# Rework of the QKV and rotary stage, the early w_o loads and the attention output product

A Trainium2 kernel in Tile, reviewed for correctness before it was run.

## The reference

~~~python
import jax, jax.numpy as jnp
from jax import lax
import numpy as np
D_MODEL = 1024
BATCH = 1
SEQ = 512
DEPTH = 2
DEC_BATCH = 1
DEC_SEQ = 512
PAST_LEN = 128
N_MIXERS = 2
N_FGROUPS = 8
F_GROUP = D_MODEL // N_FGROUPS
HEAD_DIM = 128
N_HEADS = D_MODEL // HEAD_DIM
N_KV_HEADS = 2
KV_GROUP = N_HEADS // N_KV_HEADS
QKV_DIM = (N_HEADS + 2 * N_KV_HEADS) * HEAD_DIM
AXIS_DIM = HEAD_DIM // 2
ROPE_THETA = 10000.0
GRID_W = 64
Q_BLOCK = 128
D_FF = 4 * D_MODEL
EPS = 1e-6
kernel_name = "fourier_gqa_axial_hybrid_encoder"
def rms_norm(x, g):
    x32 = x.astype(jnp.float32)
    y = x32 * lax.rsqrt(jnp.mean(x32 * x32, axis=-1, keepdims=True) + EPS)
    return (y * g.astype(jnp.float32)).astype(x.dtype)
def fourier_mix(h, w_out):
    B, S, _ = h.shape
    hg = h.astype(jnp.float32).reshape(B, S, N_FGROUPS, F_GROUP)
    f = jnp.fft.fft2(hg, axes=(1, 3), norm="ortho").real
    f = f.reshape(B, S, D_MODEL).astype(h.dtype)
    return f @ w_out
def axial_angles(S):
    rows = S // GRID_W
    row = jnp.repeat(jnp.arange(rows, dtype=jnp.float32), GRID_W)
    col = jnp.tile(jnp.arange(GRID_W, dtype=jnp.float32), rows)
    inv = ROPE_THETA ** (-jnp.arange(0, AXIS_DIM, 2, dtype=jnp.float32) / AXIS_DIM)
    return row[:, None] * inv[None, :], col[:, None] * inv[None, :]
def rope_1d(x, ang):
    c = jnp.cos(ang)[:, None, :]
    s = jnp.sin(ang)[:, None, :]
    x1, x2 = jnp.split(x, 2, axis=-1)
    return jnp.concatenate([x1 * c - x2 * s, x2 * c + x1 * s], axis=-1)
def axial_rope(x, ang_row, ang_col):
    x32 = x.astype(jnp.float32)
    xr, xc = jnp.split(x32, 2, axis=-1)
    return jnp.concatenate([rope_1d(xr, ang_row), rope_1d(xc, ang_col)], axis=-1)
def gqa_attention(h, w_qkv, q_gain, k_gain, w_o):
    B, S, _ = h.shape
    qkv = h @ w_qkv
    q = qkv[..., : N_HEADS * HEAD_DIM].reshape(B, S, N_HEADS, HEAD_DIM)
    k = qkv[..., N_HEADS * HEAD_DIM:(N_HEADS + N_KV_HEADS) * HEAD_DIM].reshape(B, S, N_KV_HEADS, HEAD_DIM)
    v = qkv[..., (N_HEADS + N_KV_HEADS) * HEAD_DIM:].reshape(B, S, N_KV_HEADS, HEAD_DIM)
    q = rms_norm(q, q_gain)
    k = rms_norm(k, k_gain)
    ang_row, ang_col = axial_angles(S)
    q = axial_rope(q, ang_row, ang_col) * (HEAD_DIM ** -0.5)
    k = axial_rope(k, ang_row, ang_col)
    n_blk = S // Q_BLOCK
    qb = q.reshape(B, n_blk, Q_BLOCK, N_KV_HEADS, KV_GROUP, HEAD_DIM).transpose(1, 0, 2, 3, 4, 5)
    def one_block(q_blk):
        s = jnp.einsum("bqkgd,bskd->bkgqs", q_blk, k)
        p = jax.nn.softmax(s, axis=-1)
        return jnp.einsum("bkgqs,bskd->bqkgd", p.astype(v.dtype), v)
    o = lax.map(one_block, qb)
    o = o.transpose(1, 0, 2, 3, 4, 5).reshape(B, S, N_HEADS * HEAD_DIM).astype(h.dtype)
    return o @ w_o
def sq_relu_mlp(h, w_up, w_down):
    a = jnp.maximum(h @ w_up, 0)
    return (a * a) @ w_down
def trunk(x, fourier_norm, fourier_w_out, attn_norm, attn_w_qkv, attn_q_norm, attn_k_norm,
          attn_w_o, mlp_norm, mlp_w_up, mlp_w_down, final_norm):
    for i in range(DEPTH):
        j = i // N_MIXERS
        if i % N_MIXERS == 0:
            x = x + fourier_mix(rms_norm(x, fourier_norm[j]), fourier_w_out[j])
        else:
            x = x + gqa_attention(rms_norm(x, attn_norm[j]), attn_w_qkv[j], attn_q_norm[j],
                                  attn_k_norm[j], attn_w_o[j])
        x = x + sq_relu_mlp(rms_norm(x, mlp_norm[i]), mlp_w_up[i], mlp_w_down[i])
    return rms_norm(x, final_norm)
def setup_inputs(seed: int = 0) -> dict:
    key = jax.random.key(seed)
    ks = jax.random.split(key, 16)
    n_a = (DEPTH + N_MIXERS - 1) // N_MIXERS
    n_b = DEPTH // N_MIXERS
    f32 = jnp.float32
    def w(k, shape, fan_in):
        return jax.random.normal(k, shape, f32) * (fan_in ** -0.5)
    def gain(k, shape):
        return 1.0 + 0.02 * jax.random.normal(k, shape, f32)
    return {
        "x_prompt": jax.random.normal(ks[0], (BATCH, SEQ, D_MODEL), f32),
        "x_sample": jax.random.normal(ks[1], (DEC_BATCH, DEC_SEQ, D_MODEL), f32),
        "fourier_norm": gain(ks[2], (n_a, D_MODEL)),
        "fourier_w_out": w(ks[3], (n_a, D_MODEL, D_MODEL), D_MODEL),
        "attn_norm": gain(ks[4], (n_b, D_MODEL)),
        "attn_w_qkv": w(ks[5], (n_b, D_MODEL, QKV_DIM), D_MODEL),
        "attn_q_norm": gain(ks[6], (n_b, HEAD_DIM)),
        "attn_k_norm": gain(ks[7], (n_b, HEAD_DIM)),
        "attn_w_o": w(ks[8], (n_b, N_HEADS * HEAD_DIM, D_MODEL), N_HEADS * HEAD_DIM),
        "mlp_norm": gain(ks[9], (DEPTH, D_MODEL)),
        "mlp_w_up": w(ks[10], (DEPTH, D_MODEL, D_FF), D_MODEL),
        "mlp_w_down": w(ks[11], (DEPTH, D_FF, D_MODEL), D_FF),
        "final_norm": gain(ks[12], (D_MODEL,)),
    }
def reference(x_prompt, x_sample, fourier_norm, fourier_w_out, attn_norm, attn_w_qkv, attn_q_norm,
              attn_k_norm, attn_w_o, mlp_norm, mlp_w_up, mlp_w_down, final_norm):
    y_prompt = trunk(x_prompt, fourier_norm, fourier_w_out, attn_norm, attn_w_qkv, attn_q_norm,
                     attn_k_norm, attn_w_o, mlp_norm, mlp_w_up, mlp_w_down, final_norm)
    y_sample = trunk(x_sample, fourier_norm, fourier_w_out, attn_norm, attn_w_qkv, attn_q_norm,
                     attn_k_norm, attn_w_o, mlp_norm, mlp_w_up, mlp_w_down, final_norm)
    return (y_prompt, y_sample)
_drawn_inputs = setup_inputs
def setup_inputs(seed=0):
    import zlib
    import numpy as np
    out = dict(_drawn_inputs(seed))
    spreads = {}
    factors = {'fourier_norm': 4.252,
     'attn_norm': 8.0,
     'attn_q_norm': 8.0,
     'attn_k_norm': 8.0,
     'final_norm': 2.895}
    for name, (base, spread) in spreads.items():
        noise = np.random.default_rng([zlib.crc32(name.encode()), seed]).standard_normal(out[name].shape)
        drawn = base * np.exp(spread * noise) if base else spread * noise
        out[name] = __import__('jax').numpy.asarray(drawn.astype(out[name].dtype))
    for name, factor in factors.items():
        out[name] = (out[name] * factor).astype(out[name].dtype)
    return out
~~~

## The kernel before

This version passed the check below.

Parts that the change does not touch are left out, as marked.

~~~python
import math
from contextlib import nullcontext
import numpy as np
import concourse.bass as bass
import concourse.tile as tile
from concourse import mybir
from concourse._compat import with_exitstack
from concourse.masks import make_identity
F32 = mybir.dt.float32
F32R = mybir.dt.float32r
BF16 = mybir.dt.bfloat16
AF = mybir.ActivationFunctionType
ALU = mybir.AluOpType
AX = mybir.AxisListType
P = 128
D = 1024
S = 512
NSEQ = 2
NT = S // P
KC = D // P
DFF = 4096
NF = DFF // P
NH = 8
NKV = 2
HD = 128
EPS = 1e-6
GRID_W = 64
ROPE_THETA = 10000.0
NP = NF // 2
AHEAD = 8
PLAIN = 2
ROW, SUM = ("b11", "b21"), ("b22", "t1", "t2", "t3", "t4")
GROUPS = ((0, 4), (4, 4), (8, 4), (12, 4)), ((2, 4), (6, 4), (10, 2), (12, 4))
# ... lines 34 to 36 left out
def trunk_kernel(ctx, tc, x_in, xt_in, y_out, dcos, dsin, feat, rope, gfour, gcol, grow, gfin,
# ... lines 38 to 40 left out
    cons = ctx.enter_context(tc.tile_pool(name="cons", bufs=1))
    rawp = ctx.enter_context(tc.tile_pool(name="rawp", bufs=5))
    wp = ctx.enter_context(tc.tile_pool(name="wp", bufs=4))
    act = ctx.enter_context(tc.tile_pool(name="act", bufs=38))
    tmp = ctx.enter_context(tc.tile_pool(name="tmp", bufs=8))
    sm = ctx.enter_context(tc.tile_pool(name="sm", bufs=24))
    psp = ctx.enter_context(tc.tile_pool(name="psp", bufs=8, space=bass.MemoryType.PSUM))
    drm = ctx.enter_context(tc.tile_pool(name="drm", bufs=1, space=bass.MemoryType.DRAM))
# ... lines 49 to 52 left out
    def slot(shape, dt):
        return act.tile(shape, dt, tag="u4", name=nm("u"))
    def tm(shape=(P, 512), dt=F32):
        return tmp.tile(list(shape), dt, tag="t2", name=nm("t"))
    def small(n=4):
        return sm.tile([P, n], F32, tag="s", name=nm("s"), padded_shape=[P, 8])
    def ps():
        return psp.tile([P, 512], F32, tag="ps", name=nm("ps"))
    def f32(ap):
        return ap.bitcast(F32)
    def mm3(out, lh, ll, rh, rl, first, last):
        nc.tensor.matmul(out, lh, rh, start=first, stop=False)
        nc.tensor.matmul(out, lh, rl, start=False, stop=False)
        nc.tensor.matmul(out, ll, rh, start=False, stop=last)
    def split(dst_hi, dst_lo, src, eng=nc.vector):
        nc.scalar.copy(dst_hi, src)
        eng.tensor_sub(dst_lo, src, f32(dst_hi))
    def split_scaled(dst_hi, dst_lo, src, scale):
        nc.scalar.activation(dst_hi, src, AF.Copy, scale=scale)
        nc.vector.scalar_tensor_tensor(dst_lo, src, scale, f32(dst_hi), ALU.mult, ALU.subtract)
    def load_raw(src, shape=(P, 1024)):
        raw = rawp.tile(list(shape), F32, tag="raw", name=nm("raw"))
        nc.sync.dma_start(raw, src)
        return raw
    def own():
        w = wp.tile([P, 2, 1024], F32R, tag="w", name=nm("w"))
        return w[:, 0], w[:, 1]
    def narrow():
        w = slot([P, 2, 512], F32R)
        return w[:, 0], w[:, 1]
    def halves(raw, n=512, home=own):
        hi, lo = home()
        split(hi[:, : 2 * n], lo[:, : 2 * n], raw)
        return [(hi[:, i * n : (i + 1) * n], lo[:, i * n : (i + 1) * n]) for i in range(2)]
    def lent():
        return slot([P, 1024], F32R), slot([P, 1024], F32R)
    def load_w(src, eng=nc.vector, parts=1, home=own):
        raw = load_raw(src)
        w = home()
# ... lines 92 to 95 left out
    def sumsq(xt, out):
        junk = tm((P, 1024), BF16)
        nc.scalar.activation(junk, xt, AF.Square, accum_out=out)
    def rsqrt(out, ss, n, inv, room=None):
        for step in rsqrt_steps(out, ss, n, inv, room=room):
            step()
    def rsqrt_steps(out, ss, n, inv, more=EPS, room=None):
        v, r = small(n)[:, :n], small(n)[:, :n]
        s, t = (small(n)[:, :n], small(n)[:, :n]) if room is None else (room[:, :n], room[:, n : 2 * n])
# ... lines 105 to 118 left out
    def xt(q, fo):
        return xs[q, fo // 2][:, fo % 2]
    def square(q, fo, n=512, alone=False, first=0):
        if fo == first:
            acc[q] = tm()
# ... lines 124 to 127 left out
        elif fo != first:
            nc.gpsimd.tensor_add(acc[q][:, :n], acc[q][:, :n], s[:, :n])
    def sums(q, n=NT):
        o = ps()
        parts = [acc[q]] + ([apart.pop(q)] if q in apart else [])
# ... lines 133 to 136 left out
        return o[:, 0 : 2 * n : 2], o[:, 64:]
    def spread(r, n=NT):
        o, rows = ps()[:, : n * P], tm()
        for t in range(n):
# ... lines 141 to 147 left out
    park = drm.tile([NSEQ, 4, P, 2, 512], F32, name="park")
    def put_away(q, i):
        nc.sync.dma_start(park[q, i], xs[q, i])
    class Blocks:
        def __init__(self, g0):
            self.g0, self.f, self.r, self.rows, self.b = g0, {}, {}, {}, {}
        def gain(self, q, fo):
            if (q, fo // 2) not in self.f:
                self.f[q, fo // 2] = slot([P, 2, 512], F32)
# ... lines 157 to 167 left out
        def put(self, name, f):
            h = slot([P, 2, 512], F32R), slot([P, 2, 512], F32R)
            split(h[0], h[1], f)
            self.b.setdefault(name, []).append(h)
        def first(self, i):
            self.norm(0, i)
            h = slot([P, 2, 512], F32R), slot([P, 2, 512], F32R)
            nc.scalar.copy(h[0], self.f[0, i])
            self.b.setdefault("b11" if i < 2 else "b21", []).append(h)
        def first_lo(self, i):
            h = self.b["b11" if i < 2 else "b21"][i % 2]
            nc.vector.tensor_sub(h[1], self.f[0, i], f32(h[0]))
# ... lines 180 to 235 left out
    def table(src, n):
        raw = rawp.tile([P, n], F32, tag="raw", name=nm("raw"))
# ... lines 238 to 244 left out
    def begin():
# ... lines 246 to 254 left out
        gc = cons.tile([P, 4 * KC], F32, name="gc")
# ... lines 256 to 260 left out
    mask = cons.tile([P, 1], F32, name="mask")
    nc.vector.memset(mask, 1.0)
    nc.vector.memset(mask[0:1, :], 0.0)
    ones = cons.tile([P, 2], F32, name="ones")
    nc.vector.memset(ones, 1.0)
    ident = cons.tile([P, P], F32, name="ident")
# ... lines 267 to 290 left out
    class Front:
# ... lines 292 to 296 left out
        def squares(self, i):
            sumsq(xa[self.q, 2 * self.c + i], self.ss[:, i : i + 1])
        def gain(self, i):
            self.xg[i] = slot([P, D], F32)
            nc.vector.tensor_mul(self.xg[i], xa[self.q, 2 * self.c + i], gr)
# ... lines 302 to 310 left out
        def chain(self, a, b):
            for step in self.steps[a:b]:
                step()
            if b == 7 and self.c == 0:
                self.rm = small(1)
                nc.vector.tensor_mul(self.rm[:, :1], self.r[:, 1:2], mask)
        def scale(self, some=slice(0, 2)):
            for x in (self.m[0], self.p[0])[some]:
                nc.scalar.activation(x, x, AF.Copy, scale=self.r[:, 0:1])
        def combine(self):
            (p1, p2), (m1, m2), r, w = self.p, self.m, self.r, 8
            stt = nc.vector.scalar_tensor_tensor
            n32 = sm.tile([P, 16], F32, tag="n32", name=nm("n32"), bufs=2)
            n = sm.tile([P, 2, 16], F32R, tag="ny", name=nm("ny"), bufs=4)
# ... lines 325 to 426 left out
    class Fold:
        def __init__(self, j):
            self.j = j
            a = rawp.tile([P, D], F32, tag="raw", name=nm("raw")) if j < 3 else slot([P, D], F32)
# ... lines 431 to 445 left out
    class FoldNyq:
        def __init__(self):
            self.w = slot([P, D], F32R)[0:72]
            nc.gpsimd.memset(f32(self.w), 0.0)
            self.d = drm.tile([2, 8, D], F32, name="nyq")
# ... lines 451 to 453 left out
        def combine(self):
# ... lines 455 to 459 left out
            for r, i in ((0, 0), (32, 1), (64, 0)):
                nc.sync.dma_start(f32(self.w[r : r + 8]), self.d[i])
    def outs(q, fos, ws, c0, n, extra=None):
        o = [ps()[:, :n] for _ in fos]
        def lhs(w, fo):
# ... lines 465 to 497 left out
    ET = mybir.EngineType
    with tc.manual_schedule(engines={ET.PE, ET.Activation, ET.DVE, ET.Pool, ET.SP}):
# ... lines 500 to 662 left out
        for fo in range(KC - 2, KC):
            gain1(fo)
    def project(q, fo, ws, parts, n=512):
        o, fs, x = ps(), slice(fo * P, (fo + 1) * P), xt(q, fo)
        for k in range(len(parts)):
# ... lines 668 to 670 left out
    spill = [{op: [drm.tile([n, P, 512], F32, name=f"spill_{l}_{op}_{g}") for g, (_, n) in enumerate(GROUPS[l])]
              for op in ROW + SUM} for l in range(2)]
    plain = [drm.tile([P, 2, 512], F32, name=f"plain_{f}") for f in range(2 * PLAIN)]
    def product(o, w, h, first=True):
        n = len(h)
        for k in range(n):
# ... lines 677 to 680 left out
    def first_product(l, blocks, rows, ahead):
# ... lines 682 to 689 left out
        class Pair:
# ... lines 691 to 694 left out
            def split_row(self):
                self.row = halves(self.raw)
            def first(self):
                self.t = slot([P, 2, 512], F32)
                self.o = ps()
# ... lines 700 to 708 left out
            def sums_13(self):
                raw, r1 = self.raw, self.r1
                a11, a21, a22 = raw[:, :512], r1[:, :512], r1[:, 512:]
                self.s = rawp.tile([P, 1024], F32, tag="raw", name=nm("raw"))
# ... lines 713 to 724 left out
            def split_4(self):
                h = slot([P, 2, 512], F32R)
                self.s4 = h[:, 0], h[:, 1]
                split(*self.s4, self.x4)
            def rest(self, nxt, fill=iter(())):
                ob, oc, od = ps(), ps(), ps()
                u2, u3, t = tm(), tm(), self.t
# ... lines 732 to 764 left out
                return t[:, 1], t[:, 0], v, u3
            def out(self, b11, b12, b21, b22, eng=nc.gpsimd, queue=nc.sync):
                p = self.p
                if l and p < PLAIN:
# ... lines 769 to 813 left out
        ahead = ahead()
        def early(ahead):
            pairs[-1].first()
            pairs[-1].second()
# ... lines 818 to 838 left out
    def second_product(l, blocks, rows, late=lambda: None, ready=lambda m: None):
# ... lines 840 to 871 left out
        def sums_raw(m, g, n):
# ... lines 873 to 875 left out
            s = rawp.tile([P, 2, n * P], F32, tag="raw", name=nm("raw"))
# ... lines 877 to 879 left out
        class Row:
# ... lines 881 to 885 left out
            def split(self):
                self.w = rows_early.pop(self.m, None) or halves(self.raw, self.n * P, (own, narrow)[self.n == 2])
            def first(self):
                self.o = ps()
                assert held["b11"] == self.g
# ... lines 891 to 896 left out
        class Sums:
# ... lines 898 to 917 left out
            def go(self, i):
# ... lines 919 to 925 left out
                product(self.o[bank], getattr(self, op), b[name], first)
                if dst is None:
                    add_e(m, self.o[bank])
                else:
# ... lines 930 to 932 left out
        held = dict.fromkeys(ROW + SUM, 0)
        b, left = {}, [len(steps) // 4] * 4
        def ahead():
            h = fetch("b11", 0, 4)
            yield
            put("b11", h)
            h = fetch("b21", 0, 4)
            raws = [row_raw(0, 0, 4)]
            yield
            raws.append(row_raw(1, 0, 4))
            h1 = fetch("t1", 0, 4)
            yield
            residual(0, 0)
            h3 = fetch("t3", 0, 4)
            yield
            put("b21", h)
            yield
            rows_early[0] = halves(raws[0], 4 * P)
            put("t1", h1)
            yield
            rows_early[1] = halves(raws[1], 4 * P)
            for m in range(2, 4):
# ... lines 955 to 963 left out
        def finish(m):
            left[m] -= 1
            if left[m] == 0:
                nc.vector.tensor_add(xs[0, m][:, 1], xs[0, m][:, 1], e[m])
                nc.vector.tensor_add(xs[1, m], xs[1, m], e[m].unsqueeze(1).broadcast_to([P, 2, 512]))
                ready(m)
        first_product(l, blocks, rows, ahead)
        e += [tm() for _ in range(4)]
        items, waiting = [], []
        for _, i, m, g, n in sorted(steps):
# ... lines 974 to 976 left out
            else:
                waiting.append(Row(m, g, n))
        assert not waiting
        later = [[2, op, 0, h] for op, h in there_later[1:]]
        def change(op, g):
            if g + 1 < len(GROUPS[l]):
                later.append([0, op, g + 1, fetch(op, g + 1, GROUPS[l][g + 1][1])])
        rows, sums = items[0]
        items[0] = [], sums
        with tc.manual_schedule(engines={ET.PE, ET.Activation, ET.DVE}):
            for r in rows:
                r.load()
                r.split()
            sums.load()
            rows[0].first()
            rows[1].first()
            put(*there_later[0])
            sums.sum_23()
            sums.sum_4()
            rows[2].first()
            rows[3].first()
            for r, step in zip(rows, (sums.split_12, sums.split_4, sums.split_3, lambda: None)):
                r.second()
                step()
            for r in rows:
                finish(r.m)
        def hook():
            for x in later:
                x[0] += 1
            if later and later[0][0] > 2:
                _, op, g, h = later.pop(0)
                b.pop(op, None)
                put(op, h)
                held[op] = g
        for k, (rows, sums) in enumerate(items):
            nrows, nsums = items[k + 1] if k + 1 < len(items) else ([], None)
            end = sums.m if sums.g == len(GROUPS[l]) - 1 else -1
            if end in (0, 2):
                late()
            with tc.manual_schedule(engines={ET.PE}):
                for r in rows:
                    r.first()
                    if r.m == 3:
                        change("b11", r.g)
# ... lines 1021 to 1053 left out
            finish(sums.m)
    hT, rs, wkv = [[], []], [], []
    def token_scale(q):
        r = sm.tile([P, NT], F32, tag="rs", name=nm("rs"), bufs=2)
        ss, room = sums(q)
        rsqrt(r, ss, NT, 1.0 / D, room)
        rs.append(r)
    def late():
        raw = slot([P, 1024], F32)
        nc.sync.dma_start(raw, w_qkv[2, len(wkv)])
        wkv.append(lent())
        split(*wkv[-1], raw)
    def ready(m):
        for q in range(NSEQ):
            for fo in range(2 * m, 2 * m + 2):
                hT[q].append(make_h(q, fo, KC))
                square(q, fo)
            put_away(q, m)
    second_product(0, blocks, rows, late, ready)
    gb = tm((P, 4, HD))
    nc.sync.dma_start(gb, grow.to_broadcast([P, 4, HD]))
    rraw = rawp.tile([P, 2, NT, HD], F32, tag="raw", name=nm("raw"))
    nc.sync.dma_start(rraw, rope)
    rt = {}
    for which, sc in (("q", HD ** -0.5), ("k", 1.0)):
        r = slot([P, 2, NT, HD], F32)
        gi = 0 if which == "q" else 2
        for i in range(2):
            for t in range(NT):
                nc.vector.scalar_tensor_tensor(r[:, i, t], rraw[:, i, t], sc, gb[:, gi + i],
                                               ALU.mult, ALU.mult)
        rt[which] = r
    def qkv(cg, q, t, ws, k0=0, k1=KC, o=None):
        o = ps() if o is None else o
        cols = slice(t * P, (t + 1) * P)
        for k in range(k0, k1):
            w = ws[k // 2]
            c = (k % 2) * 512
            mm3(o, hT[q][k][:, 0, cols], hT[q][k][:, 1, cols],
                w[0][:, c : c + 512], w[1][:, c : c + 512], k == 0, k == KC - 1)
        return o
    def head_squares(raw, h0, n, ss):
        junk = tm((P, n * HD), BF16)
        for h in range(h0, h0 + n):
            nc.scalar.activation(junk[:, (h - h0) * HD : (h - h0 + 1) * HD], raw[:, h * HD : (h + 1) * HD],
                                 AF.Square, accum_out=ss[:, h : h + 1])
    def norm_rope(raw, nh, table, ts, outs, ss=None, step=None, eng=nc.vector):
        n = nh * len(ts)
        step = nh if step is None else step
        if ss is None:
            ss = small(n)
            head_squares(raw, 0, n, ss)
        r = small(n)
        rsqrt(r[:, :n], ss[:, :n], n, 1.0 / HD)
        yield
        for h0 in range(0, n, step):
            t = ts[h0 // nh]
            t1, t2 = [tm((P, step, HD)) for _ in range(2)]
            x = raw[:, h0 * HD : (h0 + step) * HD].rearrange("p (h d) -> p h d", h=step)
            for i in range(step):
                nc.scalar.activation(x[:, i], x[:, i], AF.Copy, scale=r[:, h0 + i : h0 + i + 1])
            def every(ap):
                return ap.unsqueeze(1).broadcast_to([P, step, ap.shape[-1]])
            eng.tensor_mul(t1, x, every(table[:, 0, t]))
            for b in range(2):
                sl, other = slice(b * 64, b * 64 + 64), slice(64 - b * 64, 128 - b * 64)
                nc.vector.tensor_mul(t2[:, :, sl], x[:, :, other], every(table[:, 1, t, sl]))
            for i in range(0, step, 2):
                nc.gpsimd.tensor_add(outs[(h0 + i) // 2].rearrange("p (h d) -> p h d", h=2),
                                     t1[:, i : i + 2], t2[:, i : i + 2])
            yield
    vt, kr, kT, qr = {}, {}, {}, {}
    heads_out, ahead = Blocks(None), []
    def transpose_k(q):
        for h in range(NKV):
            pt = ps()
            for t in range(NT):
                nc.tensor.transpose(pt[:, t * P : (t + 1) * P],
                                    kr[q][:, t, h * HD : (h + 1) * HD], ident)
            kk = slot([P, 2, 512], F32R)
            split(kk[:, 0], kk[:, 1], pt)
            kT[q, h] = kk
    def transpose_q(q, h):
        pt = ps()
        c = (h % 2) * HD
        for t in range(NT):
            nc.tensor.transpose(pt[:, t * P : (t + 1) * P], qr[q, h // 2][:, t, c : c + HD], ident)
        qT = slot([P, 2, 512], F32R)
        split(qT[:, 0], qT[:, 1], pt)
        return qT
    def scores(q, h, qT, t):
        kk = kT[q, h // 4]
        s = ps()
        cols = slice(t * P, (t + 1) * P)
        mm3(s, qT[:, 0, cols], qT[:, 1, cols], kk[:, 0], kk[:, 1], True, True)
        m, sm_ = small(1), small(1)
        nc.vector.tensor_reduce(m[:, :1], s, AX.X, ALU.max, negate=True)
        p = tm()
        nc.scalar.activation(p, s, AF.Exp, bias=m[:, :1], accum_out=sm_[:, :1])
        nc.vector.reciprocal(sm_[:, :1], sm_[:, :1])
        nc.gpsimd.tensor_scalar(p, p, sm_[:, :1], 1.0, ALU.mult, ALU.mult)
        return p
    def transpose_p(probs, sc):
        pt = ps()
        for t in range(NT):
            nc.tensor.transpose(pt[:, t * P : (t + 1) * P], probs[t][:, sc * P : (sc + 1) * P], ident)
        k = slot([P, 2, 512], F32R)
        split(k[:, 0], k[:, 1], pt)
        return k
    def values(q, h, pts):
        o = ps()
        c = (h // 4) * HD
        for sc in range(NT):
            vh, vl = vt[q][0][:, sc, c : c + HD], vt[q][1][:, sc, c : c + HD]
            mm3(o, vh, vl, pts[sc][:, 0], pts[sc][:, 1], sc == 0, sc == NT - 1)
        i, j = h // 2, h % 2
        name = "b11" if h < 4 else "b21"
# ... lines 1171 to 1178 left out
    kept = [drm.tile([4, P, 2, 512], F32, name=f"kept_{m}") for m in range(4)]
    def load_parts(m):
        r = [rawp.tile([P, 1024], F32R, tag="raw", name=nm("raw")) for _ in range(2)]
        for i in range(2):
            nc.sync.dma_start(f32(r[i]), w_o[m, 1 - i])
        return r
    def keep():
        r = load_parts(0)
        yield
        for m in range(4):
            x1, x2, y1, y2 = [x[:, i : i + 512] for x in r for i in (0, 512)]
            def put(i, x):
                h = tm((P, 512), F32R)
                split_in_place(h, x)
                nc.sync.dma_start(kept[m][i][:, 0], f32(h))
                nc.gpsimd.dma_start(kept[m][i][:, 1], f32(x))
            def add(out, a, b, op=ALU.subtract):
                nc.vector.tensor_tensor(out=f32(out), in0=f32(a), in1=f32(b), op=op)
            add(y1, y1, x1)
            add(x1, x1, x2, ALU.add)
            put(0, x1)
            yield
            add(x2, x2, y1)
            put(2, y1)
            yield
            add(y2, y2, x2)
            put(1, x2)
            yield
            put(3, y2)
            if m < 3:
                r = load_parts(m + 1)
            yield
    def split_in_place(h, x):
        nc.scalar.copy(h, f32(x))
        nc.vector.tensor_sub(x, f32(x), f32(h))
    def load_kept():
        i = len(ahead)
        if i < 4:
            w = load_w(w_o[i, 0], nc.vector, 2)
        elif i in (8, 9):
            w = load_w(w_a22[i - 8])
        else:
            t = wp.tile([P, 2, 1024], F32R, tag="w", name=nm("w"))
            for j in range(2):
                m, k = (2 * (i % 2) + j, i // 2 - 1) if i < 8 else (i - 10, 3 * j)
                nc.sync.dma_start(f32(t)[:, :, j * 512 : j * 512 + 512], kept[m][k])
            w = t[:, 0], t[:, 1]
        ahead.append([(w[0][:, i : i + 512], w[1][:, i : i + 512]) for i in (0, 512)])
    transposes = {(2, 1, 3): 0, (0, 0, 3): 1}
    begun = [qkv(2, 0, t, wkv, 0, KC - 2) for t in range(NT)]
    token_scale(0)
    keeping, turned = keep(), iter(())
    for cg in (2, 0, 1):
        ws = wkv if cg == 2 else [load_w(w_qkv[cg, u], home=own if u < 2 else lent) for u in range(4)]
        for q in range(NSEQ):
            if cg == 2:
                vt[q] = (slot([P, NT, 256], F32R), slot([P, NT, 256], F32R))
                kr[q] = slot([P, NT, 256], F32)
            else:
                for i in range(2):
                    qr[q, 2 * cg + i] = slot([P, NT, 256], F32)
            for t in range(NT if (cg, q) != (1, 1) else 2):
                if (cg, q, t) in transposes:
                    transpose_k(transposes[cg, q, t])
                if (cg, q, t) == (1, 1, 1):
                    first = transpose_q(0, 0)
                if (cg, q) == (2, 0):
                    o = qkv(cg, q, t, ws, KC - 2, KC, begun[t])
                else:
                    o = qkv(cg, q, t, ws)
                if (cg, q, t) == (2, 0, 0):
                    token_scale(1)
                r = rs[q][:, t : t + 1]
                if cg == 2:
                    raw = tm((P, 256))
                    nc.scalar.activation(raw, o[:, :256], AF.Copy, scale=r)
                    split_scaled(vt[q][0][:, t], vt[q][1][:, t], o[:, 256:], r)
                    todo = norm_rope(raw, NKV, rt["k"], [t], [kr[q][:, t]])
                else:
                    raw = slot([P, 512], F32) if (cg, q, t) == (1, 1, 1) else tm()
                    nc.scalar.activation(raw, o, AF.Copy, scale=r)
                    todo = norm_rope(raw, 4, rt["q"], [t], [qr[q, 2 * cg + i][:, t] for i in range(2)])
                next(todo)
                for _ in turned:
                    pass
                turned = todo
                if cg != 2 or q or t:
                    next(keeping, None)
    heads = [(q, h) for q in range(NSEQ) for h in range(NH)]
    raw, ss = slot([P, 1024], F32), small(8)
    o = qkv(1, 1, 2, ws)
    probs = [scores(*heads[0], first, t) for t in range(NT)]
    nc.scalar.activation(raw[:, :512], o, AF.Copy, scale=rs[1][:, 2:3])
    head_squares(raw, 0, 4, ss)
    qT = transpose_q(*heads[1])
    for _ in turned:
        pass
    o = qkv(1, 1, 3, ws)
    nc.scalar.activation(raw[:, 512:], o, AF.Copy, scale=rs[1][:, 3:4])
    todo = norm_rope(raw, 4, rt["q"], [2, 3], [qr[1, 2 + i][:, t] for t in (2, 3) for i in range(2)],
                     ss, 2, nc.gpsimd)
    assert next(keeping, 0) == 0
    for n in range(1, len(heads) + 1):
        pts, nxt = [], []
        for t in range(NT):
            if n < len(heads):
                nxt.append(scores(*heads[n], qT, t))
            pts.append(transpose_p(probs, t))
            if n > 2 and t == 0:
                next(todo, None)
        last = nxt[-1] if nxt else last
        if n + 1 < len(heads):
            qT = transpose_q(*heads[n + 1])
        values(*heads[n - 1], pts)
        if n == 2:
            head_squares(raw, 4, 4, ss)
        probs = nxt
        if n in (6, 8, 10, 12):
            load_kept()
    blocks = Blocks(2 * KC)
    nc.scalar.activation(one[:, :1], last[:, :1], AF.Sqrt)
    todo, e = heads_out.plain_sums(), [tm() for _ in range(4)]
    load_xs(0, park[0])
    def add(x, o):
        nc.vector.tensor_add(x, o, x)
    def common(m, *xs):
        for x in xs:
            nc.gpsimd.dma_start(x, e[m], accum_op=ALU.add)
    def turn(*steps):
        for i in range(5):
            if i < 4:
                yield i, 0
            if i:
                yield i - 1, 1
    with tc.manual_schedule(engines={ET.PE}):
        o = {}
        for m, i in turn():
            if i == 0:
                o[m] = ps()
            product(o[m], ahead[m][i], heads_out.operand(("b11", "b21")[i]), i == 0)
            if i:
                add(xs[0, m][:, 0], o[m])
                load_kept()
            else:
                nc.scalar.copy(e[m], o[m])
            if m + i > 1:
                next(todo)
        load_xs(1, park[1])
        for k, name in enumerate(("t2", "t3", "t4")):
            h = heads_out.operand(name)
            for m in range(4):
                o = ps()
                product(o, ahead[4 + 2 * k + m // 2][m % 2], h)
                if k < 2:
                    add(e[m], o)
                    common(m, *((xs[1, m][:, 0],), (xs[0, m][:, 1], xs[1, m][:, 1]))[k])
                else:
                    add(xs[0, m][:, 1], o)
                if k:
                    fo = 2 * m + k - 1
                    square(0, fo, alone=fo == KC - 1)
                if k == 2:
                    blocks.gain(0, 2 * m)
                    blocks.gain(0, 2 * m + 1)
                    put_away(0, m)
                if m % 2:
                    load_kept()
                next(todo, None)
        o = {}
        for j, (m, i) in enumerate(turn()):
            if i == 0:
                o[m] = ps()
            product(o[m], ahead[10 + m][i], heads_out.operand(("t1", "b22")[i]), i == 0)
            fo = 2 * m + 1 - i
            add(xt(1, fo), o[m])
            square(1, fo, first=1)
            blocks.gain(1, fo)
            if i:
                put_away(1, m)
            if j == 0:
                blocks.root(0)
            if j == 2:
                blocks.spread(0)
            if 1 < j < 6:
                blocks.first(j - 2)
            if 2 < j < 7:
                blocks.first_lo(j - 3)
    second_product(1, blocks, ())
    ats = []
    for f in range(2 * PLAIN):
        raw = load_raw(plain[f], (P, 2, 512))
        hi, lo = slot([P, 2, 512], F32R), slot([P, 2, 512], F32R)
        split(hi, lo, raw)
        ats.append([(hi[:, q], lo[:, q]) for q in range(NSEQ)])
    ws = [load_w(w_down[f]) for f in range(2 * PLAIN)]
    gf = rawp.tile([P, D], F32, tag="raw", name="gf")
    nc.sync.dma_start(gf, gfin.to_broadcast([P, D]))
    class Out:
        def __init__(self, parts=1):
            self.ss, self.r = small(parts), small(1)[:, 0:1]
        def square(self, x, i=0):
            junk = tm((P, x.shape[-1]), BF16)
            nc.scalar.activation(junk, x, AF.Square, accum_out=self.ss[:, i : i + 1])
        def root(self, i):
            more = small(1)[:, 0:1]
            steps = rsqrt_steps(self.r, self.ss[:, i : i + 1], 1, 1.0 / D, more)
            if i > 1:
                nc.vector.tensor_add(more, self.ss[:, 0:1], self.ss[:, 1:2])
            nc.vector.tensor_scalar(more, more if i > 1 else self.ss[:, 0:1], 1.0 / D, EPS, ALU.mult, ALU.add)
            return steps
    class OutT:
        def __init__(self, q, n):
            self.q, self.n, self.r, self.y = q, n, small(n), []
        def gain(self, fo):
            if fo % 2 == 0:
                self.y.append(slot([P, 2, self.n * P], F32))
            nc.scalar.activation(self.y[fo // 2][:, fo % 2], xt(self.q, fo)[:, : self.n * P], AF.Copy,
                                 scale=gc[:, 3 * KC + fo : 3 * KC + fo + 1])
        def root(self):
            ss, room = sums(self.q, self.n)
            rsqrt(self.r[:, : self.n], ss, self.n, 1.0 / D, room)
        def spread(self):
            self.rows = spread(self.r, self.n)[:, : self.n * P]
        def write(self, i):
            nc.vector.tensor_mul(self.y[i], self.y[i], self.rows.unsqueeze(1).broadcast_to([P, 2, self.n * P]))
            nc.sync.dma_start(y_out[self.q][i], self.y[i])
    def tokens(t):
        x = slot([P, D], F32)
        for h in range(2):
            o = ps()
            for k in range(4):
                nc.tensor.transpose(o[:, k * P : (k + 1) * P], xt(1, 4 * h + k)[:, t * P : (t + 1) * P], ident)
            nc.scalar.copy(x[:, h * 512 : (h + 1) * 512], o)
        return x
    with tc.manual_schedule(engines={ET.PE, ET.Activation, ET.DVE, ET.Pool, ET.SP}):
        oa, ob, oc, oe = OutT(0, 4), OutT(1, 2), Out(2), Out(3)
        for fo in range(KC):
            project(0, fo, ws, [a[0] for a in ats])
            square(0, fo)
            oa.gain(fo)
        xtok = [tokens(2), tokens(3)]
        for fo in range(KC):
            project(1, fo, ws, [a[1] for a in ats], 256)
            square(1, fo, 256, fo == KC - 1)
            ob.gain(fo)
            if fo == 1:
                oa.root()
# ... lines 1426 to 1432 left out
        def tile(t, c0, c1, at=0, mid=lambda: None):
            o = ps()[:, : c1 - c0]
            for k in range(len(ats)):
                ak, wk = ats[k][1], ws[k]
                cols = slice(t * P, (t + 1) * P)
                mm3(o, ak[0][:, cols], ak[1][:, cols], wk[0][:, c0:c1], wk[1][:, c0:c1], k == 0, k == len(ats) - 1)
                if k == at:
                    mid()
# ... lines 1441 to 1443 left out
        def write(x, y, r, i):
            sl = slice(i * 512, i * 512 + 512)
            nc.vector.scalar_tensor_tensor(y[:, sl], x[:, sl], r, gf[:, sl], ALU.mult, ALU.mult)
        o = [tile(2, 0, 512, 2, ob.root)]
        add(x, o[0], 0, 512)
        oc.square(x[:, :512], 0)
        o.append(tile(2, 512, 1024, 1, ob.spread))
        ob.write(0)
        add(x, o[1], 512, 1024)
        oc.square(x[:, 512:], 1)
        o = [tile(3, 0, 512)]
        ob.write(1)
        ob.write(2)
        root = oc.root(1)
        for step in root[:2]:
            step()
        ob.write(3)
        for step in root[2:]:
            step()
        add(z, o[0], *groups[0])
        oe.square(z[:, :512], 0)
        write(x, y[0], oc.r, 0)
        o += [tile(3, *g) for g in groups[1:]]
        add(z, o[1], *groups[1])
        oe.square(z[:, 512:768], 1)
        write(x, y[0], oc.r, 1)
        nc.sync.dma_start(y_out[2][:P], y[0])
        add(z, o[2], *groups[2])
        oe.square(z[:, 768:], 2)
        nc.vector.tensor_mul(y[1][:, 512:768], z[:, 512:768], gf[:, 512:768])
        root = oe.root(2)
        root[0]()
        root[1]()
        nc.vector.tensor_mul(y[1][:, 768:], z[:, 768:], gf[:, 768:])
        for step in root[2:]:
            step()
        nc.scalar.activation(y[1][:, 512:], y[1][:, 512:], AF.Copy, scale=oe.r)
        nc.scalar.dma_start(y_out[2][P:, 512:], y[1][:, 512:])
        write(z, y[1], oe.r, 0)
        nc.sync.dma_start(y_out[2][P:, :512], y[1][:, :512])
TOK = np.concatenate([np.arange(128), [256], np.arange(511, 384, -1),
                      np.arange(128, 256), np.arange(384, 256, -1)])
TOKT = np.concatenate([np.arange(257), np.arange(511, 256, -1)])
_D0 = np.arange(8)[:, None] * 128
FEA = np.concatenate([(_D0 + np.arange(64)).reshape(-1),
                      (_D0 + np.concatenate([[64], np.arange(127, 64, -1)])).reshape(-1)])
def _constants():
# ... lines 1491 to 1521 left out
    col = np.tile(np.arange(GRID_W, dtype=f), S // GRID_W)
    inv = (f(ROPE_THETA) ** (-np.arange(0, HD // 2, 2, dtype=f) / f(HD // 2))).astype(f)
    ar, ac = row[:, None] * inv[None, :], col[:, None] * inv[None, :]
    c = np.concatenate([np.cos(ar), np.cos(ac), np.cos(ar), np.cos(ac)], axis=1).astype(f)
    sn = np.concatenate([-np.sin(ar), -np.sin(ac), np.sin(ar), np.sin(ac)], axis=1).astype(f)
    rope = np.stack([c, sn])[:, TOKT].reshape(2, NT, P, HD).transpose(2, 0, 1, 3)
    return dcos, dsin, feat, np.ascontiguousarray(rope)
def kernel(**inputs):
# ... lines 1530 to 1538 left out
    def pairs(x):
        return x.reshape(S, D)[TOKT].T.reshape(4, 2, P, S).swapaxes(1, 2)
    def down(p0, n, blocks):
        w = i["mlp_w_down"].reshape(2, NF // 2, 2, P, 4, 2, P)[:, p0 : p0 + n]
        return np.stack([w[:, :, int(b[1]) - 1, :, :, int(b[0]) - 1].transpose(0, 3, 2, 1, 4).reshape(2, 4, P, n * P)
# ... lines 1544 to 1551 left out
    arrays = {
# ... lines 1553 to 1560 left out
        "gfour": np.tile(i["fourier_norm"][:, FEA], (P, 1)),
# ... lines 1562 to 1579 left out
    ap = {k: nc.dram_tensor(k, v.shape, mybir.dt.from_np(v.dtype), kind="ExternalInput").ap()
          for k, v in arrays.items()}
    outs = [nc.dram_tensor(n, s, F32, kind="ExternalOutput").ap()
# ... lines 1583 to 1599 left out
~~~

## The change

The QKV stage should keep ScalarE and the weight loads moving. Head squares and scaled heads are read straight from the PSUM product with the token scale folded into the norm factor, the next column group's weights are loaded and split a step at a time, and ScalarE's order is fixed by a manual schedule. The first w_o rows are split in halves spread over the head loop. In the output product, accumulating DMAs give way to VectorE adds, and the t4 product accumulates on top of the t3 product in PSUM.

~~~diff
--- before.py
+++ after.py
@@ -1091,28 +1091,32 @@
             c = (k % 2) * 512
             mm3(o, hT[q][k][:, 0, cols], hT[q][k][:, 1, cols],
                 w[0][:, c : c + 512], w[1][:, c : c + 512], k == 0, k == KC - 1)
         return o
-    def head_squares(raw, h0, n, ss):
+    def head_squares(raw, h0, n, ss, scale=1.0):
         junk = tm((P, n * HD), BF16)
         for h in range(h0, h0 + n):
             nc.scalar.activation(junk[:, (h - h0) * HD : (h - h0 + 1) * HD], raw[:, h * HD : (h + 1) * HD],
-                                 AF.Square, accum_out=ss[:, h : h + 1])
-    def norm_rope(raw, nh, table, ts, outs, ss=None, step=None, eng=nc.vector):
+                                 AF.Square, scale=scale, accum_out=ss[:, h : h + 1])
+    def norm_rope(raw, nh, table, ts, outs, ss=None, step=None, eng=nc.vector, scale=None):
         n = nh * len(ts)
         step = nh if step is None else step
         if ss is None:
             ss = small(n)
-            head_squares(raw, 0, n, ss)
+            head_squares(raw, 0, n, ss, 1.0 if scale is None else scale)
+            yield
         r = small(n)
         rsqrt(r[:, :n], ss[:, :n], n, 1.0 / HD)
+        if scale is not None:
+            nc.vector.tensor_scalar(r[:, :n], r[:, :n], scale, 1.0, ALU.mult, ALU.mult)
         yield
         for h0 in range(0, n, step):
             t = ts[h0 // nh]
             t1, t2 = [tm((P, step, HD)) for _ in range(2)]
-            x = raw[:, h0 * HD : (h0 + step) * HD].rearrange("p (h d) -> p h d", h=step)
+            y = raw[:, h0 * HD : (h0 + step) * HD].rearrange("p (h d) -> p h d", h=step)
+            x = y if scale is None else tm((P, step, HD))
             for i in range(step):
-                nc.scalar.activation(x[:, i], x[:, i], AF.Copy, scale=r[:, h0 + i : h0 + i + 1])
+                nc.scalar.activation(x[:, i], y[:, i], AF.Copy, scale=r[:, h0 + i : h0 + i + 1])
             def every(ap):
                 return ap.unsqueeze(1).broadcast_to([P, step, ap.shape[-1]])
             eng.tensor_mul(t1, x, every(table[:, 0, t]))
             for b in range(2):
@@ -1211,74 +1215,103 @@
     def split_in_place(h, x):
         nc.scalar.copy(h, f32(x))
         nc.vector.tensor_sub(x, f32(x), f32(h))
     def load_kept():
-        i = len(ahead)
+        w, i = None, len(ahead)
         if i < 4:
-            w = load_w(w_o[i, 0], nc.vector, 2)
+            raw, w = slot([P, 1024], F32), own()
+            nc.sync.dma_start(raw, w_o[i, 0])
         elif i in (8, 9):
             w = load_w(w_a22[i - 8])
         else:
             t = wp.tile([P, 2, 1024], F32R, tag="w", name=nm("w"))
             for j in range(2):
                 m, k = (2 * (i % 2) + j, i // 2 - 1) if i < 8 else (i - 10, 3 * j)
                 nc.sync.dma_start(f32(t)[:, :, j * 512 : j * 512 + 512], kept[m][k])
             w = t[:, 0], t[:, 1]
-        ahead.append([(w[0][:, i : i + 512], w[1][:, i : i + 512]) for i in (0, 512)])
+        ahead.append([(w[0][:, c : c + 512], w[1][:, c : c + 512]) for c in (0, 512)])
+        for j in range(2 if i < 4 else 0):
+            yield
+            split(*ahead[i][j], raw[:, j * 512 : j * 512 + 512])
     transposes = {(2, 1, 3): 0, (0, 0, 3): 1}
     begun = [qkv(2, 0, t, wkv, 0, KC - 2) for t in range(NT)]
     token_scale(0)
     keeping, turned = keep(), iter(())
-    for cg in (2, 0, 1):
-        ws = wkv if cg == 2 else [load_w(w_qkv[cg, u], home=own if u < 2 else lent) for u in range(4)]
-        for q in range(NSEQ):
-            if cg == 2:
-                vt[q] = (slot([P, NT, 256], F32R), slot([P, NT, 256], F32R))
-                kr[q] = slot([P, NT, 256], F32)
-            else:
-                for i in range(2):
-                    qr[q, 2 * cg + i] = slot([P, NT, 256], F32)
-            for t in range(NT if (cg, q) != (1, 1) else 2):
-                if (cg, q, t) in transposes:
-                    transpose_k(transposes[cg, q, t])
-                if (cg, q, t) == (1, 1, 1):
-                    first = transpose_q(0, 0)
-                if (cg, q) == (2, 0):
-                    o = qkv(cg, q, t, ws, KC - 2, KC, begun[t])
+    ws = {2: wkv}
+    def next_ws(cg):
+        ws[cg], raw = [], []
+        for u in range(4):
+            raw.append(load_raw(w_qkv[cg, u]))
+            if u:
+                yield
+                split_ws(cg, raw[u - 1])
+        yield
+        split_ws(cg, raw[3])
+        yield
+    def split_ws(cg, raw):
+        w = (own if len(ws[cg]) < 2 else lent)()
+        split(*w, raw)
+        ws[cg].append(w)
+    def tile_qkv(cg, q, t):
+        if (cg, q, t) in transposes:
+            transpose_k(transposes[cg, q, t])
+        if (cg, q) == (2, 0):
+            o = qkv(cg, q, t, ws[cg], KC - 2, KC, begun[t])
+        else:
+            o = qkv(cg, q, t, ws[cg])
+        if (cg, q, t) == (2, 0, 0):
+            token_scale(1)
+        r = rs[q][:, t : t + 1]
+        if cg == 2:
+            split_scaled(vt[q][0][:, t], vt[q][1][:, t], o[:, 256:], r)
+            return norm_rope(o, NKV, rt["k"], [t], [kr[q][:, t]], scale=r)
+        outs = [qr[q, 2 * cg + i][:, t] for i in range(2)]
+        if (cg, q, t) != (1, 1, 1):
+            return norm_rope(o, 4, rt["q"], [t], outs, scale=r)
+        raw = slot([P, 512], F32)
+        nc.scalar.activation(raw, o, AF.Copy, scale=r)
+        return norm_rope(raw, 4, rt["q"], [t], outs)
+    with tc.manual_schedule(engines={ET.Activation}):
+        for cg in (2, 0, 1):
+            later = next_ws({2: 0, 0: 1}[cg]) if cg != 1 else iter(())
+            for q in range(NSEQ):
+                if cg == 2:
+                    vt[q] = (slot([P, NT, 256], F32R), slot([P, NT, 256], F32R))
+                    kr[q] = slot([P, NT, 256], F32)
                 else:
-                    o = qkv(cg, q, t, ws)
-                if (cg, q, t) == (2, 0, 0):
-                    token_scale(1)
-                r = rs[q][:, t : t + 1]
-                if cg == 2:
-                    raw = tm((P, 256))
-                    nc.scalar.activation(raw, o[:, :256], AF.Copy, scale=r)
-                    split_scaled(vt[q][0][:, t], vt[q][1][:, t], o[:, 256:], r)
-                    todo = norm_rope(raw, NKV, rt["k"], [t], [kr[q][:, t]])
-                else:
-                    raw = slot([P, 512], F32) if (cg, q, t) == (1, 1, 1) else tm()
-                    nc.scalar.activation(raw, o, AF.Copy, scale=r)
-                    todo = norm_rope(raw, 4, rt["q"], [t], [qr[q, 2 * cg + i][:, t] for i in range(2)])
-                next(todo)
-                for _ in turned:
-                    pass
-                turned = todo
-                if cg != 2 or q or t:
-                    next(keeping, None)
+                    for i in range(2):
+                        qr[q, 2 * cg + i] = slot([P, NT, 256], F32)
+                for t in range(NT if (cg, q) != (1, 1) else 2):
+                    if (cg, q, t) == (1, 1, 1):
+                        first = transpose_q(0, 0)
+                    todo = tile_qkv(cg, q, t)
+                    next(todo)
+                    for _ in turned:
+                        pass
+                    if q or t > 1 or cg == 0:
+                        next(later, None)
+                    for _ in range(cg != 2 or q):
+                        next(keeping, None)
+                    next(todo)
+                    turned = todo
+            for _ in later:
+                pass
     heads = [(q, h) for q in range(NSEQ) for h in range(NH)]
     raw, ss = slot([P, 1024], F32), small(8)
-    o = qkv(1, 1, 2, ws)
-    probs = [scores(*heads[0], first, t) for t in range(NT)]
-    nc.scalar.activation(raw[:, :512], o, AF.Copy, scale=rs[1][:, 2:3])
-    head_squares(raw, 0, 4, ss)
-    qT = transpose_q(*heads[1])
-    for _ in turned:
-        pass
-    o = qkv(1, 1, 3, ws)
-    nc.scalar.activation(raw[:, 512:], o, AF.Copy, scale=rs[1][:, 3:4])
+    with tc.manual_schedule(engines={ET.Activation}):
+        o = qkv(1, 1, 2, ws[1])
+        probs = [scores(*heads[0], first, t) for t in range(NT)]
+        nc.scalar.activation(raw[:, :512], o, AF.Copy, scale=rs[1][:, 2:3])
+        qT = transpose_q(*heads[1])
+        for _ in turned:
+            pass
+        o = qkv(1, 1, 3, ws[1])
+        nc.scalar.activation(raw[:, 512:], o, AF.Copy, scale=rs[1][:, 3:4])
+        head_squares(raw, 0, 4, ss)
     todo = norm_rope(raw, 4, rt["q"], [2, 3], [qr[1, 2 + i][:, t] for t in (2, 3) for i in range(2)],
                      ss, 2, nc.gpsimd)
     assert next(keeping, 0) == 0
+    first_rows = (None for _ in range(4) for _ in load_kept())
     for n in range(1, len(heads) + 1):
         pts, nxt = [], []
         for t in range(NT):
             if n < len(heads):
@@ -1292,19 +1325,16 @@
         values(*heads[n - 1], pts)
         if n == 2:
             head_squares(raw, 4, 4, ss)
         probs = nxt
-        if n in (6, 8, 10, 12):
-            load_kept()
+        if n > 6:
+            next(first_rows, None)
     blocks = Blocks(2 * KC)
     nc.scalar.activation(one[:, :1], last[:, :1], AF.Sqrt)
     todo, e = heads_out.plain_sums(), [tm() for _ in range(4)]
     load_xs(0, park[0])
     def add(x, o):
         nc.vector.tensor_add(x, o, x)
-    def common(m, *xs):
-        for x in xs:
-            nc.gpsimd.dma_start(x, e[m], accum_op=ALU.add)
     def turn(*steps):
         for i in range(5):
             if i < 4:
                 yield i, 0
@@ -1317,33 +1347,36 @@
                 o[m] = ps()
             product(o[m], ahead[m][i], heads_out.operand(("b11", "b21")[i]), i == 0)
             if i:
                 add(xs[0, m][:, 0], o[m])
-                load_kept()
+                list(load_kept())
             else:
                 nc.scalar.copy(e[m], o[m])
             if m + i > 1:
                 next(todo)
         load_xs(1, park[1])
+        o = {}
         for k, name in enumerate(("t2", "t3", "t4")):
             h = heads_out.operand(name)
             for m in range(4):
-                o = ps()
-                product(o, ahead[4 + 2 * k + m // 2][m % 2], h)
                 if k < 2:
-                    add(e[m], o)
-                    common(m, *((xs[1, m][:, 0],), (xs[0, m][:, 1], xs[1, m][:, 1]))[k])
+                    o[m] = ps()
+                product(o[m], ahead[4 + 2 * k + m // 2][m % 2], h, k < 2)
+                if k == 0:
+                    add(e[m], o[m])
+                    square(0, 2 * m)
+                    add(xs[0, m][:, 1], e[m])
+                elif k == 1:
+                    add(xs[1, m][:, 1], o[m])
+                    add(xs[1, m], e[m].unsqueeze(1).broadcast_to([P, 2, 512]))
+                    blocks.gain(0, 2 * m)
                 else:
-                    add(xs[0, m][:, 1], o)
-                if k:
-                    fo = 2 * m + k - 1
-                    square(0, fo, alone=fo == KC - 1)
-                if k == 2:
-                    blocks.gain(0, 2 * m)
+                    add(xs[0, m][:, 1], o[m])
+                    square(0, 2 * m + 1, alone=m == 3)
                     blocks.gain(0, 2 * m + 1)
                     put_away(0, m)
                 if m % 2:
-                    load_kept()
+                    list(load_kept())
                 next(todo, None)
         o = {}
         for j, (m, i) in enumerate(turn()):
             if i == 0:
@@ -1360,10 +1393,12 @@
             if j == 2:
                 blocks.spread(0)
             if 1 < j < 6:
                 blocks.first(j - 2)
-            if 2 < j < 7:
+            if 2 < j < 5:
                 blocks.first_lo(j - 3)
+        for i in range(2, 4):
+            blocks.first_lo(i)
     second_product(1, blocks, ())
     ats = []
     for f in range(2 * PLAIN):
         raw = load_raw(plain[f], (P, 2, 512))
~~~

## The check

The check is the build for the chip, then a run in the instruction-level simulator with its race detector on. The run must end, and the outputs must be finite and agree with the reference within bounds. The ways it can end:

A. it passes
B. a data race: two accesses to the same memory (SBUF, PSUM or DRAM) that nothing orders, a PSUM bank conflict among them
C. a semaphore race: a wait that different increments can meet, or an increment or clear that is not ordered with a wait and can change what the wait sees
D. deadlock or hang: instructions wait on each other for ever, whether the build finds the cycle, the simulator stops, or the run times out
E. NaN or inf turns up in an output or on the way
F. wrong values: finite, but they differ from the reference by more than the check allows
G. a read of memory that was never written or still holds another tile's data, or an access out of bounds
H. the build refuses the kernel: no space, an operand or instruction that the hardware rules do not allow, or a check of the builder such as low-precision accumulation
I. the chip stops the program with an error

## The review, before the run

**Generator counts.** `norm_rope` without `ss` now yields after the squares, after the root and after each step. `next(todo)` runs twice per trip and `for _ in turned` finishes the rest one trip later. The last call passes `ss`, so it skips the new yield. It still takes its root at n=3 and its steps at n=4 to 7, before `qr[1, 2]` is transposed at n=11.

`keep()` yields 1 + 16 = 17 times. The new loop calls it 4 (cg 2, q 1) + 8 + 6 = 18 times, so `assert next(keeping, 0) == 0` holds.

`next_ws` yields five times. Group 2 gives it six calls and group 0 gives eight, and `for _ in later` drains any remainder, so `ws[cg]` holds four entries before use.

`first_rows` has eight items, and the last half split runs on the ninth call. n=7 to 16 gives ten calls. The remaining `load_kept` callers shown wrap it in `list(...)`, so the generator body does run.

**Slots, in program order.** A pinned ScalarE order deadlocks only if some first write needs a slot that later code frees.
- `u4` (38) is tightest at (2,1,3). It holds hT 16, wkv 8, rt 2, vt 4, kr 2 and lent 4, which is 36. The first `kT` makes 37. The second arrives after the last read of `kr[0]`, so it stays at 37.
- In group 0 the fifth `next_ws` call at (0,1,0) gives hT 16, rt 1, vt 4, kT 4, lent 8 and qr 2 to 4, at most 37. `rt["k"]` was last read at (0,0,0).
- `raw` (5): at most two from `next_ws` plus two from `load_parts`.
- `w` (4): two for each of two groups. The w_o rows come after both groups are finished.
- `t2` (8): `t1`, `t2`, `x` and a short-lived `junk` or `h`. The head loop still peaks at four `probs` plus four `nxt`.
- PSUM (8): four `begun` banks plus one for `sums`. Afterwards there are two product banks, the previous one held until `turned`, plus a transpose.

**Norm arithmetic.** `AF.Square` with `scale=r` sums (r·o)², as before. The root is multiplied by `scale`, and `x` is o times that product. `x` is in SBUF, so GpSimd never reads PSUM. Tile (1,1,1) still copies to a slot and uses `scale=None`.

**Readiness of transposes.** `kr[0]` is complete after `turned` in (2,1,0) and is used at (2,1,3). `kr[1]` is complete in (0,0,0) and is used at (0,0,3).

**Output product.** Let e1 be P(b11)+P(t2).
- Old totals: xs[1][:,0] gains e1, xs[1][:,1] gains e1+P(t3), and xs[0][:,1] gains e1+P(t3)+P(t4).
- New k=0 adds e1 to xs[0][:,1].
- New k=1 adds P(t3) to xs[1][:,1], then e1 to both halves by the broadcast add.
- New k=2 accumulates t4 onto the bank holding P(t3) and adds that bank to xs[0][:,1].

The totals are equal. `product(..., k < 2)` passes a false `first` only at k=2, so the written bits left by t3 make it accumulate. The Trainium skill's PSUM page says a matmul without `first_mm` adds where the bit is set. Each `o[m]` owns a bank, four are live, and no other product starts in them. The DVE read between the two products is ordered by tile dependencies, and the `t1`/`b22` loop already uses this pattern.

**Squares, gains and lows.** The order of `square(0, ·)` stays 0,2,4,6,1,3,5,7 with only fo=7 `alone`. xs[0][:,0] is final before k=0. `put_away(0, m)` follows the last add. `first_lo` still runs for 0 to 3 before `second_product(1, ...)`.

**Early w_o rows.** `ahead[i]` is appended before its halves are split, but all four are complete at n=15, before the first product reads them. The comprehension variable is now `c`, and `i` stays intact.

**Least trusted place.** `u4` is at 37 of 38 in group 2. Next is the earlier `blocks.gain(0, 2 * m)`, which adds four slots at k=1 beside the unseen `plain_sums`. Roughly xs 8, four operands of 4 and gains 4 make 28, plus a few raw sums, which leaves room.

Chances: A 88%, B 1%, C 1%, D 5%, E 1%, F 2%, G 1%, H 1%, I 0%.

Forecast: A.

## The result

The version passed the check. It also gave the right result on a Trainium2 chip.

## Which parts matter

Each of these was run through the same check:

- the change without its part at lines 1105 to 1217 (from `head_squares(raw, 0, n, ss)`) of the kernel before: gave wrong values ("output 0 (1, 512, 1024): relative error 1.398e+00 (under 2e-2 is asked for); farthest at (0, 211, 25): -10.415877342224121 for 9.390928268432617 / output 1 (1, 512, 1024): relative error 1.381e+00 (under 2e-2 is asked for); farthest at (0, 437, 527): 9.73604965209961 for -9.449583053588867")
- the change without its part at lines 1281 to 1306 (from `for n in range(1, len(heads) + 1):`) of the kernel before: was refused by the build ("IndexError: list index out of range /   line 1622, in kernel: trunk_kernel(tc, [ap["x0"], ap["x1"]], [ap["xt0"], ap["xt1"]], outs, ap["dcos"], ap["dsin"], /   line 1350, in trunk_kernel: product(o[m], ahead[m][i], heads_out.operand(("b11", "b21")[i]), i == 0)")

## Why

The version passed, and it gave the right result on a chip. Two runs with a part left out show which edits depend on each other.

**Generators.** `load_kept` is now a generator, so calling it without advancing it does nothing. The run without the part at lines 1281 to 1306 shows this. It restores `if n in (6, 8, 10, 12):` with a bare `load_kept()`, so `ahead` stays empty and `product(o[m], ahead[m][i], ...)` stops with "IndexError: list index out of range". The full version advances `first_rows` whenever `n > 6`. That is ten calls, and the eight yields are passed on the ninth, at n=15. The later callers use `list(load_kept())`.

`keep()` has 1 + 16 yields and gets 4 + 8 + 6 = 18 calls. `next_ws` has five yields and gets six calls in group 2 and eight in group 0. `for _ in later:` drains the rest. A count too small for `keep` would trip `assert next(keeping, 0) == 0` (not run).

**Early w_o rows.** The run without the part at lines 1105 to 1217 gave relative errors of 1.398 and 1.381. By the printed numbers that part holds two things: the body of `norm_rope`, and the opening of `load_kept` with `raw, w = slot([P, 1024], F32), own()`.

With the opening restored, `raw` is no longer local to `load_kept`. The remaining `split(*ahead[i][j], raw[:, j * 512 : j * 512 + 512])` then takes the enclosing `raw`, the query tile, and writes it over the w_o rows. That explains errors this large. The restored norm is a weaker suspect: it drops the token scale from the squares and from the factor alike, and the two cancel except for EPS. The run does not separate the two, and neither was run alone.

**Norm factor.** Squares are taken with `scale=scale`, the root follows, then `nc.vector.tensor_scalar(r[:, :n], r[:, :n], scale, 1.0, ALU.mult, ALU.mult)`. The scaled head goes to `tm((P, step, HD))`, in SBUF. Scaling the squares but not the root would leave every head whose call passes a scale off by that token scale (not run). The only call with `nc.gpsimd` passes no scale and a `raw` from `slot`, so GpSimd never reads PSUM there.

**Output product.** Let e1 be the common sum after t2.
- At k=0, `add(xs[0, m][:, 1], e[m])` gives that half e1.
- At k=1, `add(xs[1, m][:, 1], o[m])` adds P(t3), and the broadcast add gives both halves of `xs[1, m]` e1.
- At k=2, t4 accumulates onto the bank that holds P(t3), and the bank is added to `xs[0, m][:, 1]`.

The totals equal the old ones. `product(..., h, k < 2)` passes a false `first` only at k=2, and `o[m] = ps()` runs only for `k < 2`, so the bank persists. Taking a new bank at k=2 would lose P(t3) (not run). Reading a bank between two products that accumulate in it was already done in the `t1`/`b22` loop. Four banks are held of eight.

**Slots under the fixed ScalarE order.** The build found no deadlock. The count of `u4` in group 2 reaches 37 of 38. During `transpose_k(0)` at (2,1,3), eight `wkv`, four `lent`, sixteen `hT`, two `rt`, four `vt` and two `kr` are live, plus the first `kT`. The second `kT` is first written after the last read of `kr[0]`.

**Not settled.** The peak of `u4` in the head loop and beside `plain_sums` cannot be counted from the lines shown. No run tells how much slack is left.

## On a chip

The version also gave the right result on a Trainium2 chip, so for this run little is open; that rests on the result shown. The Trainium skill's PSUM page says that two engines meeting in one bank and quadrant raise an error on the chip, and that written bits there are kept per quadrant and column. One run does not sample every timing, and no repeated runs are shown.

## The review in hindsight

The forecast was right. Two steps decided it. The first was the sum over "Old totals" and the new k=0, k=1, k=2, which showed that removing `common` and accumulating t4 onto P(t3) leave every half of `xs` the same. The second was the generator counting: "n=7 to 16 gives ten calls" for eight yields, and the remark that the callers shown wrap `load_kept` in `list(...)`. The run without lines 1281 to 1306 confirms that advancing the generator is what fills `ahead`.

There is one real gap. For the head loop the review counted `t2` but not `u4`, although `raw, w = slot([P, 1024], F32), own()` moves the w_o staging tile from `rawp` into `u4` exactly there, beside `pts`, `qT`, `kT` and the `heads_out` tiles. It named `u4` as least trusted only in group 2 and at `plain_sums`. The build settled that point, not the review.

The review also checked the norm arithmetic with and without the scale, but did not note that the token scale nearly cancels. An omission in both places would therefore hardly show in the values.

## What to carry to other kernels

When a helper becomes a generator, count its yields against its `next` calls and look for bare calls: in the run without lines 1281 to 1306 a bare `load_kept()` left the list empty and the build stopped on an index. Check also that names used after a `yield` are assigned inside the generator, since an enclosing variable of the same name can be taken silently. When a product is made to accumulate onto an earlier one, confirm that the bank is kept, that no `first` is set in between, and that the sums per destination still agree.
